# A change to a kernel

A Trainium2 kernel in raw Bass. Each change is traced through the code before it is run; then its result is given, and at the end why.

## The inputs

From the reference program:

~~~python
D_MODEL = 2048
BATCH = 1
SEQ = 256
DEPTH = 1
DEC_BATCH = 8
DEC_SEQ = 1
PAST_LEN = 2048
PAGE_SIZE = 128
N_HEADS = 8
HEAD_DIM = 64
V_DIM = 2 * HEAD_DIM
ATTN_QK_WIDTH = N_HEADS * 2 * HEAD_DIM
ATTN_V_WIDTH = N_HEADS * V_DIM
SSM_WIDTH = D_MODEL // 2
SSM_GROUP = 16
N_GROUPS = SSM_WIDTH // SSM_GROUP
STATE_DIM = 64
D_FF = 5504
CONV_W = 3
NUM_BUCKETS = 32
MAX_EXACT = NUM_BUCKETS // 2
MAX_DISTANCE = 128
Q_BLOCK = 128
LN_EPS = 1e-5
NEG_INF = -1e30
Q_END = ATTN_QK_WIDTH
K_END = 2 * ATTN_QK_WIDTH
V_END = K_END + ATTN_V_WIDTH
U_END = V_END + SSM_WIDTH
GA_END = U_END + D_MODEL
IN_WIDTH = GA_END + D_MODEL
kernel_name = 'diffattn_s5_gated_convffn_deepnorm_step'
~~~

The reference program's inputs, by name, type and shape:

~~~text
x_prompt: float32 [1, 256, 2048]
x_sample: float32 [8, 1, 2048]
cache_k: float32 [1, 160, 128, 8, 2, 64]
cache_v: float32 [1, 160, 128, 8, 128]
state_ssm_re: float32 [1, 8, 64, 64]
state_ssm_im: float32 [1, 8, 64, 64]
state_conv: float32 [1, 8, 2, 11008]
page_table: int32 [8, 16]
rel_bias: float32 [32, 8]
w_in: float32 [1, 2048, 8192]
lambda_q1: float32 [1, 64]
lambda_k1: float32 [1, 64]
lambda_q2: float32 [1, 64]
lambda_k2: float32 [1, 64]
subln_g: float32 [1, 128]
ssm_a_re: float32 [1, 64, 64]
ssm_a_im: float32 [1, 64, 64]
ssm_log_dt: float32 [1, 64]
ssm_b_re: float32 [1, 64, 64, 16]
ssm_b_im: float32 [1, 64, 64, 16]
ssm_c_re: float32 [1, 64, 16, 64]
ssm_c_im: float32 [1, 64, 16, 64]
ssm_d: float32 [1, 1024]
w_glu: float32 [1, 1024, 1024]
w_proj_attn: float32 [1, 1024, 2048]
w_proj_ssm: float32 [1, 1024, 2048]
w_out: float32 [1, 2048, 2048]
ln1_g: float32 [1, 2048]
ln1_b: float32 [1, 2048]
w_up: float32 [1, 2048, 11008]
conv_w: float32 [1, 3, 11008]
conv_b: float32 [1, 11008]
w_down: float32 [1, 5504, 2048]
ln2_g: float32 [1, 2048]
ln2_b: float32 [1, 2048]
~~~

## The kernel

This version passes the check below. Parts that the changes do not touch are left out, as marked.

~~~python
from contextlib import ExitStack
import numpy as np
import concourse.bass as bass
from concourse import mybir
ALU = mybir.AluOpType
ACT = mybir.ActivationFunctionType
AX = mybir.AxisListType
F32 = mybir.dt.float32
I32 = mybir.dt.int32
P = 128
D = 2048
T = 256
B = 8
N = T + B
H = 8
HD = 64
PAGES = 16
POOL_PAGES = 160
KW = H * 2 * HD
SW = 1024
G = 64
S = 64
C = 16
PAIRS = G // 2
FF = 5504
FT = FF // P
KT = D // P
HT = SW // P
NB = 32
SLOTS = 4
DOWN_A = 22
DOWN_B = FT - DOWN_A
ALPHA = 2.0 ** 0.25
EPS = 1e-5
LAM_INIT = 0.2
MASK = -1e30
PI = float(np.pi)
TWO_PI_DOWN = 6.2831845
MEAN_SHIFT = 1.0 / D
TOEP = 383
OH_TOEP, OH_PAGE, OH_NEW = 0, 384, 384 + PAGES * P
OH_COLS = OH_NEW + B * P
# ... lines 43 to 60 left out
def wait(eng, sem, value):
    if isinstance(value, int) and value <= 0:
        return
    eng.wait_ge(sem, value)
class Chain:
    def __init__(self, eng, sem):
        self.eng, self.sem, self.base, self.n = eng, sem, 0, 0
    def did(self, ins):
        ins.then_inc(self.sem, 1)
        self.n += 1
        return self.n
    def wait(self, n=None):
        wait(self.eng, self.sem, self.base + (self.n if n is None else n))
    def enter(self, i, first, per):
        self.outer, self.per = self.base + self.n, per
        self.base, self.n = self.outer + (i - first) * per, 0
    def leave(self, turns):
        assert self.n == self.per, (self.n, self.per)
        self.base, self.n = self.outer + turns * self.per, 0
def build(nc, a, out, scratch):
    with ExitStack() as ctx:
        def sb(name, cols, dt=F32, rows=P):
            return ctx.enter_context(nc.sbuf_tensor(name, [rows, cols], dt))
        def sem(name):
            return ctx.enter_context(nc.semaphore(name))
        w_in, w_glu, w_pa, w_ps, w_out, w_up, w_down = (
            a[name][0] for name in ("w_in", "w_glu", "w_proj_attn", "w_proj_ssm", "w_out", "w_up", "w_down"))
        ring = sb("weight_ring", SLOTS * KT * P)
        xt = sb("x_t", KT * N)
        big = sb("big", FT * N)
        gd = sb("gates_or_down", SLOTS * DOWN_A * P)
        mm = sb("matrices_or_merged", KT * N)
        att = sb("att", H * N)
        yg = sb("ssm_y", HT * N)
        c_rows = sb("c_rows", 2 * HT * P)
        conv_state = sb("conv_state_t", 2 * FT * 2 * B)
        conv_par = sb("conv_par", 4 * 2 * FT)
        par_rows = sb("parameter_rows", 4 * P)
        ln_par = sb("ln_par", 4 * KT)
        kv_new = sb("kv_new", 2 * KW)
        q_s = sb("q_sample", H * B)
        x0_rows = sb("x0_rows", 4 * P)
        x0 = sb("x0", 4 * P)
        xf = sb("x_final", 2 * 9 * PAIRS)
        ln_rows = xf[:, 0:4 * P]
        ident = sb("ident", P)
        ones = sb("ones", P)
        mean_w = sb("mean_w", P)
        v_mean_w = sb("v_mean_w", P)
        small = sb("small", 592)
        bias_pg = sb("bias_pages", PAGES * H)
        bias_nw = sb("bias_new", B * H)
        scan_par = sb("scan_par", 7 * PAIRS)
        score, prob = mm[:, KW:KW + 272], mm[:, KW + 272:KW + 544]
        page_no = sb("page_numbers", B * PAGES, I32, rows=1)
        multiples_i = q_s[:, 0:32].bitcast(I32)
        bank = [ctx.enter_context(nc.psum_tensor(f"bank{i}", [P, 512], F32)) for i in range(8)]
        def slot(j, kt):
            return ring[:, (j * KT + kt) * P:(j * KT + kt + 1) * P]
        def slot3(j, k0, k1):
            return ring[:, (j * KT + k0) * P:(j * KT + k1) * P].rearrange("p (k m) -> p k m", m=P)
        def down_slot(j, kt):
            return gd[:, (j * DOWN_A + kt) * P:(j * DOWN_A + kt + 1) * P]
        def xtile(k):
            return xt[:, k * N:(k + 1) * N]
        x3 = xt[:, :].rearrange("p (k n) -> p k n", n=N)
# ... lines 127 to 130 left out
        q_all = big[:, 10 * KW:11 * KW]
        st_rows = gd[0:2 * B, 0:2 * FF]
        k_new, v_new = kv_new[:, 0:KW], kv_new[:, KW:2 * KW]
        gate = gd[:, 0:2 * KT * N]
        merged = mm
        diag_q = mm[:, 0:KW]
        o_rows = c_rows[0:16, 0:KW]
        hid = big
        def cutter(tensor, start, end):
            at = [start]
            def cut(cols):
                at[0] += cols
                assert at[0] <= end
                return tensor[:, at[0] - cols:at[0]]
            return cut
        gcut = cutter(gd, 0, SLOTS * DOWN_A * P)
        bias = gcut(H * 384)
        u_all = gcut(HT * N)
        q_t, k_t, v_t, u_t = gcut(N), gcut(N), gcut(N), gcut(N)
# ... lines 150 to 159 left out
        mst = bcut(512)
        ang = bcut(2048)
        MT = mm[:, 0:HT * 512].rearrange("p (t c) -> p t c", t=HT)
        fcut = cutter(att, 0, H * N)
        acc = [fcut(N) for _ in range(4)]
        th = [fcut(N) for _ in range(2)]
        up10 = fcut(40)
        up_rows = yg[0:10, 0:512]
        cent_sq = c_rows[:, 0:4 * N]
        std_sb = yg[:, 512:512 + N]
        def sems(*names):
            return [sem(n) for n in names]
        ring_in = sems(*(f"weights_in{j}" for j in range(SLOTS)))
        down_in = sems(*(f"down_in{j}" for j in range(4)))
        k_in = sems(*(f"k_in{j}" for j in range(4)))
        v_in = sems(*(f"v_in{j}" for j in range(4)))
        xs_in, tab_in, par_in, st_in = sems("x_in", "table_in", "params_in", "state_in")
        rows_in, b_in, c_in, x0_in, page_in = sems("scan_rows_in", "b_in", "c_in", "x0_in", "pages_in")
        toep_out, toep_in = sems("toeplitz_out", "toeplitz_in")
        kv_stored, out_stored, upr_stored, y_stored = sems("kv_stored", "out_stored", "up_rows_stored", "y_stored")
# ... lines 180 to 185 left out
        slot_done, z_read, zv_read = sems("m_tiles_done", "m_tiles_read_by_act", "m_tiles_read_by_dve")
# ... lines 187 to 201 left out
        sq_ready, ms_done, root_ready, att_ready, glu_t, ssm_ready, merged_ready, r_ready = sems(
            "squares_ready", "mean_squares", "roots_ready", "att_ready", "glu_tanh", "ssm_ready", "merged_ready",
            "residual_ready")
        mean_done, cent_ready, csq_ready, var_done, std_ready, norm_ready, h_ready = sems(
            "mean_done", "centred", "centred_squares", "var_done", "std_ready", "normalised", "h_ready")
        tap0, tap_done, th_ready, th_used, hid_ready = sems("tap0", "taps_done", "tanh_ready", "tanh_used", "hidden_ready")
        upt_done, upt_read, down_used, yt_done, yt_read = sems(
            "up_rows_transposed", "up_rows_copied", "down_slots_used", "y_transposed", "y_copied")
        block = ctx.enter_context(nc.Block())
        L1, L2 = 4 * H, 8 * H
        GLU, PROJ, OUT = L2 + HT, L2 + HT + KT, L2 + HT + 2 * KT
        UP = OUT + 2 * FT
        @block.sync
        def _(sp):
            def load_slot(n, j, *parts):
                wait(sp, slot_done, n - SLOTS + 1)
                k0 = 0
                for w, rows, col in parts:
                    src = w[0:rows, bass.ds(col, P)].rearrange("(k p) m -> p k m", p=P)
                    sp.dma_start(slot3(j, k0, k0 + rows // P), src).then_inc(ring_in[j], 16)
                    k0 += rows // P
# ... lines 223 to 319 left out
            with sp.Fori(0, HT // 4) as i:
                for j in range(4):
                    load_slot(L2 + 4 * i + j, j, (w_glu, SW, i * 4 * P + j * P))
            with sp.Fori(0, KT // 4) as i:
                for j in range(4):
                    load_slot(GLU + 4 * i + j, j, (w_pa, SW, i * 4 * P + j * P), (w_ps, SW, i * 4 * P + j * P))
            with sp.Fori(0, KT // 4) as i:
                for j in range(4):
                    load_slot(PROJ + 4 * i + j, j, (w_out, D, i * 4 * P + j * P))
            def load_up(n, pairs):
                for q in range(pairs):
                    load_slot(OUT + 4 * n + 2 * q, 2 * q, (w_up, D, n * 2 * P + q * P))
                    load_slot(OUT + 4 * n + 2 * q + 1, 2 * q + 1, (w_up, D, FF + n * 2 * P + q * P))
            def store_up(n, pairs):
                sp.wait_ge(upt_read, n + 1)
                for v in range(2):
                    rows = up_rows.rearrange("r (q v m) -> r v q m", q=2, v=2)[:, v, 0:pairs, :]
                    cols = bass.ds(v * FF + n * 2 * P, pairs * P)
                    sp.dma_start(out["conv_prompt"][:, cols].rearrange("r (q m) -> r q m", m=P),
                                 rows[0:2]).then_inc(upr_stored, 16)
                    sp.dma_start(out["conv_sample"][0, :, 1, cols].rearrange("r (q m) -> r q m", m=P),
                                 rows[2:10]).then_inc(upr_stored, 16)
            load_up(0, 2)
            with sp.Fori(1, FT // 2) as n:
                load_up(n, 2)
                store_up(n - 1, 2)
            load_up(FT // 2, 1)
            store_up(FT // 2 - 1, 2)
            def load_down(n):
                for m in range(2):
                    for h, (k0, k1) in enumerate(((0, DOWN_A), (DOWN_A, FT))):
                        j = 2 * m + h
                        wait(sp, down_used, 4 * n + j - 3)
                        dst = gd[:, j * DOWN_A * P:(j * DOWN_A + k1 - k0) * P].rearrange("p (k m) -> p k m", m=P)
                        src = w_down[k0 * P:k1 * P, bass.ds(n * 2 * P + m * P, P)].rearrange("(k p) m -> p k m", p=P)
                        sp.dma_start(dst, src).then_inc(down_in[j], 16)
            load_down(0)
            store_up(FT // 2, 1)
            with sp.Fori(1, KT // 2) as n:
                load_down(n)
            for c in range(3):
                sp.wait_ge(yt_read, 4 * c + 4)
                rows = big[:, c * D:(c + 1) * D]
                if c < 2:
# ... lines 364 to 435 left out
                                          bass.bass_isa.ReduceOp.max).then_inc(gmax_ready, 1)
            for b in range(B):
                score_products(b)
        @block.tensor
        def _(pe):
            def transpose(dst, src):
                k = src.shape[0]
                return pe.transpose(dst, src, ident[0:k, 0:k])
# ... lines 444 to 507 left out
            def m_tile(j, dst, arrived, rhs):
                pe.wait_ge(ring_in[j], arrived)
                k_tiles = len(rhs)
                for k in range(k_tiles):
                    last = pe.matmul(dst[:, 0:N], slot(j, k), rhs[k], start=(k == 0), stop=(k == k_tiles - 1))
                last.then_inc(slot_done, 1)
# ... lines 514 to 670 left out
                for j in range(4):
                    pe.wait_ge(z_read, L2 + 4 * i + j - 1)
                    m_tile(j, bank[j % 2], 16 * (2 * H + i + 1), y_tiles)
            branch_tiles = ([att[:, k * N:(k + 1) * N] for k in range(HT)], [big[:, k * N:(k + 1) * N] for k in range(HT)])
            pe.wait_ge(z_read, GLU)
            pe.wait_ge(att_ready, 1)
            pe.wait_ge(ssm_ready, HT)
            def proj(i):
                for j in range(4):
                    wait(pe, zv_read, 4 * i + j - 1)
                    pe.wait_ge(ring_in[j], 16 * (2 * H + 2) + 32 * (i + 1))
                    for s in range(2):
                        for k in range(HT):
                            last = pe.matmul(bank[2 * s + j % 2][:, 0:N], slot(j, s * HT + k), branch_tiles[s][k],
                                             start=(k == 0), stop=(k == HT - 1))
                    last.then_inc(slot_done, 1)
            proj(0)
            with pe.Fori(1, 4) as i:
                proj(i)
            def mean_tile(n):
                return pe.matmul(bank[6][:, 0:N], mean_w[:, :], xtile(n), start=(n == 0), stop=(n == KT - 1))
            out_base = 16 * (2 * H + 2) + 32 * 4
            for n in range(KT):
                j = n % 4
                pe.wait_ge(zv_read, KT + n - 1)
                pe.wait_ge(ring_in[j], out_base + 16 * (n // 4 + 1))
                for k in range(KT):
                    if n == 0:
                        pe.wait_ge(merged_ready, k + 1)
                    last = pe.matmul(bank[n % 2][:, 0:N], slot(j, k), merged[:, k * N:(k + 1) * N],
                                     start=(k == 0), stop=(k == KT - 1))
                last.then_inc(slot_done, 1)
                if n:
                    pe.wait_ge(zv_read, KT + n)
                    mean_tile(n - 1)
            pe.wait_ge(zv_read, 2 * KT)
            mean_tile(KT - 1).then_inc(mean_done, 1)
            def variance(ln):
                for n in range(KT):
                    if n % 4 == 0:
                        pe.wait_ge(csq_ready, 4 * ln + n // 4 + 1)
                    last = pe.matmul(bank[7][:, 0:N], mean_w[:, :], big[:, n * N:(n + 1) * N], start=(n == 0),
                                     stop=(n == KT - 1))
                last.then_inc(var_done, 1)
            variance(0)
            up_base = out_base + 16 * 4
            def up_rows_out(n, pairs):
                pe.wait_ge(tap0, 4 * n + 2 * pairs)
                wait(pe, upt_read, n)
                for t in range(2 * pairs):
                    last = transpose(bank[4][0:10, t * P:(t + 1) * P], up10[:, t * 10:(t + 1) * 10])
                last.then_inc(upt_done, 1)
            def up(n, pairs, first=False):
                for t in range(2 * pairs):
                    pe.wait_ge(zv_read, 2 * KT + (0 if first else 4 * (n - 1) + t + 1))
                    pe.wait_ge(ring_in[t], up_base + 16 * (n + 1))
                    for k in range(KT):
                        if first and t == 0:
                            pe.wait_ge(h_ready, k + 1)
                        last = pe.matmul(bank[t][:, 0:N], slot(t, k), xtile(k), start=(k == 0), stop=(k == KT - 1))
                    last.then_inc(slot_done, 1)
                    if t == 0 and not first:
                        up_rows_out(n - 1, 2)
            up(0, 2, True)
            with pe.Fori(1, FT // 2) as n:
                up(n, 2)
            up(FT // 2, 1)
            down_base = 2 * KT + 2 * FT
            for n in range(KT):
                i, m = n // 2, n % 2
                pe.wait_ge(zv_read, down_base + max(0, n - 1))
                for h, (k0, k1) in enumerate(((0, DOWN_A), (DOWN_A, FT))):
                    pe.wait_ge(down_in[2 * m + h], 16 * (i + 1))
                    for k in range(k0, k1):
                        if n == 0:
                            pe.wait_ge(hid_ready, k + 1)
                        last = pe.matmul(bank[n % 2][:, 0:N], down_slot(2 * m + h, k - k0), hid[:, k * N:(k + 1) * N],
                                         start=(k == 0), stop=(k == FT - 1))
                    last.then_inc(down_used, 1)
                if n == 0:
                    up_rows_out(FT // 2, 1)
                if n:
                    pe.wait_ge(zv_read, down_base + n)
                    mean_tile(n - 1)
            pe.wait_ge(zv_read, down_base + KT)
# ... lines 756 to 768 left out
        def _(act):
# ... lines 770 to 901 left out
            for h in range(H):
                act.wait_ge(ms_done, h + 1)
                act.activation(sq[:, h * N:(h + 1) * N], bank[4 + h % 4][:, 0:N], ACT.Sqrt,
                               bias=small[:, 5:6]).then_inc(root_ready, 1)
            for j in range(HT):
                act.wait_ge(slot_done, L2 + j + 1)
                wait(act, ssm_ready, j - 1)
                act.activation(big[:, 4352 + (j % 2) * N:4352 + (j % 2 + 1) * N], bank[j % 2][:, 0:N], ACT.Tanh,
                               scale=0.25).then_inc(z_read, 1)
            def norm(ln):
                for g in range(4):
                    act.wait_ge(cent_ready, 4 * ln + g + 1)
                    act.activation(big[:, 4 * g * N:4 * (g + 1) * N], xt[:, 4 * g * N:4 * (g + 1) * N],
                                   ACT.Square).then_inc(csq_ready, 1)
                act.wait_ge(var_done, ln + 1)
                act.activation(std_sb, bank[7][:, 0:N], ACT.Sqrt, bias=small[:, 6:7]).then_inc(std_ready, 1)
                for k in range(KT):
                    act.wait_ge(norm_ready, 4 * ln + k // 4 + 1)
                    act.activation(xtile(k), xtile(k), ACT.Identity, scale=ln_par[:, 32 * ln + k:32 * ln + k + 1],
                                   bias=ln_par[:, 32 * ln + 16 + k:32 * ln + 17 + k]).then_inc(h_ready, 1)
            norm(0)
            def par(w, tile):
                return conv_par[:, bass.ds(w * 2 * FT + tile, 1)]
            def up_rows_copy(n, pairs):
                act.wait_ge(upt_done, n + 1)
                wait(act, upr_stored, 64 * n)
                copy(up_rows[:, 0:2 * pairs * P], bank[4][0:10, 0:2 * pairs * P]).then_inc(upt_read, 1)
            def up(n, pairs, first=False):
                for q in range(pairs):
                    wait(act, hid_ready, 2 * (n - 1) + q + 1)
                    for v in range(2):
                        t = 2 * q + v
                        tile = 2 * n + q + v * FT
                        act.wait_ge(slot_done, OUT + 4 * n + t + 1)
                        act.activation(acc[t], bank[t][:, 0:N], ACT.Identity, scale=par(2, tile), bias=par(3, tile))
                        if t == 0:
                            wait(act, upt_done, n)
                        copy(up10[:, t * 10:(t + 1) * 10], bank[t][:, T - 2:N]).then_inc(tap0, 1)
                    if q == 0 and not first:
                        up_rows_copy(n - 1, 2)
                    act.wait_ge(tap_done, 4 * n + 2 * q + 1)
                    act.activation(th[q], acc[2 * q], ACT.Tanh, scale=0.5).then_inc(th_ready, 1)
            up(0, 2, True)
            with act.Fori(1, FT // 2) as n:
                up(n, 2)
            up(FT // 2, 1)
            up_rows_copy(FT // 2, 1)
            norm(1)
        @block.vector
        def _(dve):
            ch = Chain(dve, dve_c)
            def row(k):
                return yg[0:PAIRS, k * P:(k + 1) * P]
            def link(ins):
                ch.did(ins)
                ch.wait()
# ... lines 958 to 1055 left out
                def par(k):
                    return scan_par[:, bass.ds(k * PAIRS + n, 1)]
# ... lines 1058 to 1208 left out
            sq = big[:, 2 * KW + 64:2 * KW + 64 + H * N]
            dve.wait_ge(root_ready, H)
            link(dve.reciprocal(sq, sq))
            dve.scalar_tensor_tensor(att[:, :], att[:, :], small[:, 30:31], sq, ALU.mult, ALU.mult).then_inc(att_ready, 1)
            for j in range(HT):
                dve.wait_ge(z_read, L2 + j + 1)
                dve.scalar_tensor_tensor(big[:, j * N:(j + 1) * N], big[:, 4352 + (j % 2) * N:4352 + (j % 2 + 1) * N],
                                         1.0, yg[:, j * N:(j + 1) * N], ALU.add, ALU.mult).then_inc(ssm_ready, 1)
            def merge(i):
                for j in range(4):
                    n = 4 * i + j
                    one, two = (big[:, 5000 + k * 2 * N + (j % 2) * N:5000 + k * 2 * N + (j % 2 + 1) * N] for k in range(2))
                    wait(dve, merged_ready, n - 1)
                    dve.wait_ge(slot_done, GLU + n + 1)
                    n1 = ch.did(dve.scalar_tensor_tensor(one, gate[:, bass.ds(n * N, N)], 1.0, bank[j % 2][:, 0:N],
                                                         ALU.add, ALU.mult))
                    dve.scalar_tensor_tensor(two, gate[:, bass.ds((KT + n) * N, N)], 1.0, bank[2 + j % 2][:, 0:N],
                                             ALU.add, ALU.mult).then_inc(zv_read, 1)
                    ch.wait(n1)
                    dve.wait_ge(zv_read, n + 1)
                    dve.scalar_tensor_tensor(merged[:, bass.ds(n * N, N)], two, 0.25, one, ALU.mult, ALU.add
                                             ).then_inc(merged_ready, 1)
            merge(0)
            with dve.Fori(1, 4) as i:
                ch.enter(i, 1, 4)
                merge(i)
            ch.leave(3)
            def residual(n, j, done, count):
                dve.wait_ge(done, count)
                tile = xt[:, bass.ds(n * N, N)]
                dve.scalar_tensor_tensor(tile, tile, 2 * ALPHA, bank[j % 2][:, 0:N], ALU.mult, ALU.add).then_inc(zv_read, 1)
            def norm(ln):
                dve.wait_ge(mean_done, ln + 1)
                for g in range(4):
                    c3 = x3[:, 4 * g:4 * g + 4, :]
                    dve.tensor_tensor(c3, c3, bank[6][:, 0:N].unsqueeze(1).to_broadcast([P, 4, N]),
                                      ALU.subtract).then_inc(cent_ready, 1)
                dve.wait_ge(std_ready, ln + 1)
                link(dve.reciprocal(std_sb, std_sb))
                for g in range(4):
                    c3 = x3[:, 4 * g:4 * g + 4, :]
                    dve.tensor_tensor(c3, c3, std_sb.unsqueeze(1).to_broadcast([P, 4, N]), ALU.mult).then_inc(norm_ready, 1)
            with dve.Fori(0, KT // 4) as n:
                for j in range(4):
                    residual(4 * n + j, j, slot_done, PROJ + 4 * n + j + 1)
            norm(0)
            state3 = conv_state[:, :].rearrange("p (t b i) -> p t b i", b=B, i=2)
            def up(n, pairs):
                for q in range(pairs):
                    for v in range(2):
                        t = 2 * q + v
                        tile = 2 * n + q + v * FT
                        y, ps = acc[t], bank[t]
                        def par(w):
                            return conv_par[:, bass.ds(w * 2 * FT + tile, 1)]
                        def old(i):
                            return state3[:, bass.ds(tile, 1), :, i].rearrange("p o b -> p (o b)")
                        dve.wait_ge(tap0, 4 * n + t + 1)
                        n1 = ch.did(dve.scalar_tensor_tensor(y[:, 1:T], ps[:, 0:T - 1], par(1), y[:, 1:T], ALU.mult, ALU.add))
                        n2 = ch.did(dve.scalar_tensor_tensor(y[:, T:N], old(1), par(1), y[:, T:N], ALU.mult, ALU.add))
                        ch.wait(n1)
                        dve.scalar_tensor_tensor(y[:, 2:T], ps[:, 0:T - 2], par(0), y[:, 2:T], ALU.mult, ALU.add
                                                 ).then_inc(zv_read, 1)
                        ch.wait(n2)
                        dve.scalar_tensor_tensor(y[:, T:N], old(0), par(0), y[:, T:N], ALU.mult, ALU.add
                                                 ).then_inc(tap_done, 1)
                    dve.wait_ge(th_ready, 2 * n + q + 1)
                    link(dve.scalar_tensor_tensor(th[q], th[q], 1.0, acc[2 * q], ALU.add, ALU.mult))
                    dve.wait_ge(tap_done, 4 * n + 2 * q + 2)
                    dve.tensor_tensor(hid[:, bass.ds((2 * n + q) * N, N)], th[q], acc[2 * q + 1], ALU.mult
                                      ).then_inc(hid_ready, 1)
            up(0, 2)
            with dve.Fori(1, FT // 2) as n:
                ch.enter(n, 1, 10)
                up(n, 2)
            ch.leave(FT // 2 - 1)
            up(FT // 2, 1)
            with dve.Fori(0, KT // 4) as n:
                for j in range(4):
                    residual(4 * n + j, j, down_used, 8 * n + 2 * j + 2)
            norm(1)
            for c in range(3):
                rows = min(P, N - c * P)
# ... lines 1292 to 1296 left out
_OUTS = [
# ... lines 1298 to 1310 left out
def kernel(**inputs):
# ... lines 1312 to 1317 left out
    for name, array in named.items():
        arrays[f"in_{name}"] = array
        args[name] = nc.dram_tensor(f"in_{name}", array.shape, mybir.dt.from_np(array.dtype), kind="ExternalInput").ap()
    for name, shape, _ in _OUTS:
        outs[name] = nc.dram_tensor(f"out_{name}", shape, F32, kind="ExternalOutput").ap()
    scratch = nc.dram_tensor("toeplitz_rows", (H, P, 384), F32, kind="Internal").ap()
# ... lines 1324 to 1327 left out
~~~

## The check

Each version is built for the chip and then run in the instruction-level simulator with its race detector on. The run must end, and the outputs must be finite and agree with the reference within bounds. A version can fail by a data race, a semaphore race, a deadlock, NaN or inf, wrong values, a read of memory that it has not written, or a refusal by the build. The simulator fills memory that was never written with NaN and refuses most reads of bytes that still belong to an earlier tile.

## Change 1, to the kernel above

~~~diff
--- before.py
+++ after.py
@@ -7,6 +7,7 @@
 AX = mybir.AxisListType
 F32 = mybir.dt.float32
 I32 = mybir.dt.int32
+F32R = mybir.dt.float32r
 P = 128
 D = 2048
 T = 256
@@ -28,8 +29,7 @@
 HT = SW // P
 NB = 32
 SLOTS = 4
-DOWN_A = 22
-DOWN_B = FT - DOWN_A
+DOWN_PARTS = ((0, 16), (16, 32), (32, FT))
 ALPHA = 2.0 ** 0.25
 EPS = 1e-5
 LAM_INIT = 0.2
@@ -86,41 +86,55 @@
         w_in, w_glu, w_pa, w_ps, w_out, w_up, w_down = (
             a[name][0] for name in ("w_in", "w_glu", "w_proj_attn", "w_proj_ssm", "w_out", "w_up", "w_down"))
         ring = sb("weight_ring", SLOTS * KT * P)
-        xt = sb("x_t", KT * N)
-        big = sb("big", FT * N)
-        gd = sb("gates_or_down", SLOTS * DOWN_A * P)
-        mm = sb("matrices_or_merged", KT * N)
-        att = sb("att", H * N)
-        yg = sb("ssm_y", HT * N)
-        c_rows = sb("c_rows", 2 * HT * P)
         conv_state = sb("conv_state_t", 2 * FT * 2 * B)
         conv_par = sb("conv_par", 4 * 2 * FT)
-        par_rows = sb("parameter_rows", 4 * P)
         ln_par = sb("ln_par", 4 * KT)
-        kv_new = sb("kv_new", 2 * KW)
-        q_s = sb("q_sample", H * B)
-        x0_rows = sb("x0_rows", 4 * P)
-        x0 = sb("x0", 4 * P)
-        xf = sb("x_final", 2 * 9 * PAIRS)
-        ln_rows = xf[:, 0:4 * P]
         ident = sb("ident", P)
         ones = sb("ones", P)
         mean_w = sb("mean_w", P)
         v_mean_w = sb("v_mean_w", P)
         small = sb("small", 592)
+        page_no = sb("page_numbers", B * PAGES, I32, rows=1)
+        def overlay(*parts):
+            with ExitStack() as stage:
+                placed = [stage.enter_context(nc.sbuf_tensor(name, [P, cols], F32)) for name, cols in parts]
+            return [t for t, (name, _) in zip(placed, parts) if not name.startswith("skip")]
+        GATES = 2 * KT * N
+        s_lo, m_hi, m_lo, a_hi, w_hi, a_lo, w_lo, s_hi = overlay(
+            ("skip_x_gates", KT * N + GATES), ("ssm_lo", HT * N), ("skip1", 704), ("merged_hi", KT * N),
+            ("merged_lo", KT * N), ("att_hi", HT * N), ("skip2", 888), ("weights_hi", 2 * KT * P), ("skip3", 32),
+            ("att_lo", HT * N), ("skip4", HT * N), ("weights_lo", 2 * KT * P), ("ssm_hi", HT * N))
+        h_hi, hid_hi, hid_lo, h_lo, late = overlay(
+            ("h_hi", KT * N), ("hidden_hi", FT * N), ("hidden_lo", FT * N), ("skip5", 4136), ("h_lo", KT * N),
+            ("skip_weights_lo", 2 * KT * P), ("ffn_scratch", 2144))
+        xt = sb("x_t", KT * N)
+        gd = sb("gates", 11264)
+        big = sb("big", FT * N)
+        mm = sb("matrices", KT * N)
+        att = sb("att", H * N)
+        yg = sb("ssm_y", HT * N)
+        c_rows = sb("c_rows", 2 * HT * P)
+        kv_new = sb("kv_new", 2 * KW)
+        par_rows = sb("parameter_rows", 4 * P)
+        x0_rows = sb("x0_rows", 4 * P)
+        x0 = sb("x0", 4 * P)
+        xf = sb("x_final", 2 * 9 * PAIRS)
+        q_s = sb("q_sample", H * B)
+        scan_par = sb("scan_par", 7 * PAIRS)
         bias_pg = sb("bias_pages", PAGES * H)
         bias_nw = sb("bias_new", B * H)
-        scan_par = sb("scan_par", 7 * PAIRS)
+        ln_rows = xf[:, 0:4 * P]
         score, prob = mm[:, KW:KW + 272], mm[:, KW + 272:KW + 544]
-        page_no = sb("page_numbers", B * PAGES, I32, rows=1)
         multiples_i = q_s[:, 0:32].bitcast(I32)
         bank = [ctx.enter_context(nc.psum_tensor(f"bank{i}", [P, 512], F32)) for i in range(8)]
         def slot(j, kt):
             return ring[:, (j * KT + kt) * P:(j * KT + kt + 1) * P]
         def slot3(j, k0, k1):
             return ring[:, (j * KT + k0) * P:(j * KT + k1) * P].rearrange("p (k m) -> p k m", m=P)
-        def down_slot(j, kt):
-            return gd[:, (j * DOWN_A + kt) * P:(j * DOWN_A + kt + 1) * P]
+        def rounded(t, k, width=N):
+            return t[:, k * width:(k + 1) * width].bitcast(F32R)
+        def weight(t, m, k):
+            return rounded(t, (m % 2) * KT + k, P)
         def xtile(k):
             return xt[:, k * N:(k + 1) * N]
         x3 = xt[:, :].rearrange("p (k n) -> p k n", n=N)
@@ -131,11 +145,9 @@
         q_all = big[:, 10 * KW:11 * KW]
         st_rows = gd[0:2 * B, 0:2 * FF]
         k_new, v_new = kv_new[:, 0:KW], kv_new[:, KW:2 * KW]
-        gate = gd[:, 0:2 * KT * N]
-        merged = mm
+        gate = gd[:, 0:GATES]
         diag_q = mm[:, 0:KW]
         o_rows = c_rows[0:16, 0:KW]
-        hid = big
         def cutter(tensor, start, end):
             at = [start]
             def cut(cols):
@@ -143,7 +155,7 @@
                 assert at[0] <= end
                 return tensor[:, at[0] - cols:at[0]]
             return cut
-        gcut = cutter(gd, 0, SLOTS * DOWN_A * P)
+        gcut = cutter(gd, 0, 11264)
         bias = gcut(H * 384)
         u_all = gcut(HT * N)
         q_t, k_t, v_t, u_t = gcut(N), gcut(N), gcut(N), gcut(N)
@@ -160,17 +172,18 @@
         mst = bcut(512)
         ang = bcut(2048)
         MT = mm[:, 0:HT * 512].rearrange("p (t c) -> p t c", t=HT)
-        fcut = cutter(att, 0, H * N)
+        fcut = cutter(late, 0, 2144)
         acc = [fcut(N) for _ in range(4)]
         th = [fcut(N) for _ in range(2)]
         up10 = fcut(40)
-        up_rows = yg[0:10, 0:512]
-        cent_sq = c_rows[:, 0:4 * N]
-        std_sb = yg[:, 512:512 + N]
+        up_rows = fcut(512)[0:10]
+        std_sb = acc[0]
+        h_tmp = [acc[1], acc[2], acc[3], th[0]]
         def sems(*names):
             return [sem(n) for n in names]
+        wh_ready, wh_used, wl_ready, hn_ready = sems("weights_hi_ready", "weights_hi_used", "weights_lo_ready",
+                                                     "h_unsplit_ready")
         ring_in = sems(*(f"weights_in{j}" for j in range(SLOTS)))
-        down_in = sems(*(f"down_in{j}" for j in range(4)))
         k_in = sems(*(f"k_in{j}" for j in range(4)))
         v_in = sems(*(f"v_in{j}" for j in range(4)))
         xs_in, tab_in, par_in, st_in = sems("x_in", "table_in", "params_in", "state_in")
@@ -205,16 +218,20 @@
         mean_done, cent_ready, csq_ready, var_done, std_ready, norm_ready, h_ready = sems(
             "mean_done", "centred", "centred_squares", "var_done", "std_ready", "normalised", "h_ready")
         tap0, tap_done, th_ready, th_used, hid_ready = sems("tap0", "taps_done", "tanh_ready", "tanh_used", "hidden_ready")
-        upt_done, upt_read, down_used, yt_done, yt_read = sems(
-            "up_rows_transposed", "up_rows_copied", "down_slots_used", "y_transposed", "y_copied")
+        upt_done, upt_read, yt_done, yt_read = sems(
+            "up_rows_transposed", "up_rows_copied", "y_transposed", "y_copied")
         block = ctx.enter_context(nc.Block())
         L1, L2 = 4 * H, 8 * H
         GLU, PROJ, OUT = L2 + HT, L2 + HT + KT, L2 + HT + 2 * KT
         UP = OUT + 2 * FT
+        SPLIT_UP, SPLIT_DOWN = OUT - GLU, UP - GLU
         @block.sync
         def _(sp):
-            def load_slot(n, j, *parts):
-                wait(sp, slot_done, n - SLOTS + 1)
+            def load_slot(n, j, *parts, split=False):
+                if split:
+                    sp.wait_ge(wl_ready, n - SLOTS - GLU + 1)
+                else:
+                    wait(sp, slot_done, n - SLOTS + 1)
                 k0 = 0
                 for w, rows, col in parts:
                     src = w[0:rows, bass.ds(col, P)].rearrange("(k p) m -> p k m", p=P)
@@ -320,16 +337,20 @@
             with sp.Fori(0, HT // 4) as i:
                 for j in range(4):
                     load_slot(L2 + 4 * i + j, j, (w_glu, SW, i * 4 * P + j * P))
+            def load_proj(i, split=True):
+                for j in range(4):
+                    load_slot(GLU + 4 * i + j, j, (w_pa, SW, i * 4 * P + j * P), (w_ps, SW, i * 4 * P + j * P),
+                              split=split)
+            load_proj(0, False)
+            with sp.Fori(1, KT // 4) as i:
+                load_proj(i)
             with sp.Fori(0, KT // 4) as i:
                 for j in range(4):
-                    load_slot(GLU + 4 * i + j, j, (w_pa, SW, i * 4 * P + j * P), (w_ps, SW, i * 4 * P + j * P))
-            with sp.Fori(0, KT // 4) as i:
-                for j in range(4):
-                    load_slot(PROJ + 4 * i + j, j, (w_out, D, i * 4 * P + j * P))
+                    load_slot(PROJ + 4 * i + j, j, (w_out, D, i * 4 * P + j * P), split=True)
             def load_up(n, pairs):
                 for q in range(pairs):
-                    load_slot(OUT + 4 * n + 2 * q, 2 * q, (w_up, D, n * 2 * P + q * P))
-                    load_slot(OUT + 4 * n + 2 * q + 1, 2 * q + 1, (w_up, D, FF + n * 2 * P + q * P))
+                    load_slot(OUT + 4 * n + 2 * q, 2 * q, (w_up, D, n * 2 * P + q * P), split=True)
+                    load_slot(OUT + 4 * n + 2 * q + 1, 2 * q + 1, (w_up, D, FF + n * 2 * P + q * P), split=True)
             def store_up(n, pairs):
                 sp.wait_ge(upt_read, n + 1)
                 for v in range(2):
@@ -345,18 +366,14 @@
                 store_up(n - 1, 2)
             load_up(FT // 2, 1)
             store_up(FT // 2 - 1, 2)
-            def load_down(n):
-                for m in range(2):
-                    for h, (k0, k1) in enumerate(((0, DOWN_A), (DOWN_A, FT))):
-                        j = 2 * m + h
-                        wait(sp, down_used, 4 * n + j - 3)
-                        dst = gd[:, j * DOWN_A * P:(j * DOWN_A + k1 - k0) * P].rearrange("p (k m) -> p k m", m=P)
-                        src = w_down[k0 * P:k1 * P, bass.ds(n * 2 * P + m * P, P)].rearrange("(k p) m -> p k m", p=P)
-                        sp.dma_start(dst, src).then_inc(down_in[j], 16)
-            load_down(0)
+            with sp.Fori(0, KT // 4) as i:
+                for o in range(12):
+                    k0, k1 = DOWN_PARTS[o % 3]
+                    j = (UP + o) % SLOTS
+                    sp.wait_ge(wl_ready, i * 12 + SPLIT_DOWN + o - SLOTS + 1)
+                    src = w_down[k0 * P:k1 * P, bass.ds(i * 4 * P + o // 3 * P, P)].rearrange("(k p) m -> p k m", p=P)
+                    sp.dma_start(slot3(j, 0, k1 - k0), src).then_inc(ring_in[j], 16)
             store_up(FT // 2, 1)
-            with sp.Fori(1, KT // 2) as n:
-                load_down(n)
             for c in range(3):
                 sp.wait_ge(yt_read, 4 * c + 4)
                 rows = big[:, c * D:(c + 1) * D]
@@ -436,6 +453,21 @@
                                           bass.bass_isa.ReduceOp.max).then_inc(gmax_ready, 1)
             for b in range(B):
                 score_products(b)
+            def low(m, off, k_tiles):
+                pool.wait_ge(wh_ready, m + 1)
+                pool.wait_ge(slot_done, GLU + m - 1)
+                cols = slice((off % 2) * KT * P, (off % 2) * KT * P + k_tiles * P)
+                pool.tensor_tensor(w_lo[:, cols].bitcast(F32R), slot3(off % SLOTS, 0, k_tiles).rearrange("p k m -> p (k m)"),
+                                   w_hi[:, cols], ALU.subtract).then_inc(wl_ready, 1)
+            with pool.Fori(0, SPLIT_DOWN // 4) as i:
+                for j in range(4):
+                    low(4 * i + j, j, KT)
+            for j in range(SPLIT_DOWN % 4):
+                low(SPLIT_DOWN - SPLIT_DOWN % 4 + j, j, KT)
+            with pool.Fori(0, KT // 4) as i:
+                for o in range(12):
+                    k0, k1 = DOWN_PARTS[o % 3]
+                    low(12 * i + SPLIT_DOWN + o, SPLIT_DOWN + o, k1 - k0)
         @block.tensor
         def _(pe):
             def transpose(dst, src):
@@ -671,35 +703,41 @@
                 for j in range(4):
                     pe.wait_ge(z_read, L2 + 4 * i + j - 1)
                     m_tile(j, bank[j % 2], 16 * (2 * H + i + 1), y_tiles)
-            branch_tiles = ([att[:, k * N:(k + 1) * N] for k in range(HT)], [big[:, k * N:(k + 1) * N] for k in range(HT)])
+            def products(m, off, sums):
+                pe.wait_ge(wh_ready, m + 1)
+                for dst, k0, highs, lows, start, _, ready in sums:
+                    for k in range(len(highs)):
+                        if ready is not None:
+                            pe.wait_ge(*ready(k))
+                        pe.matmul(dst[:, 0:N], weight(w_hi, off, k0 + k), highs[k], start=start and k == 0, stop=False)
+                        last = pe.matmul(dst[:, 0:N], weight(w_hi, off, k0 + k), lows[k], start=False, stop=False)
+                last.then_inc(wh_used, 1)
+                pe.wait_ge(wl_ready, m + 1)
+                for dst, k0, highs, _, _, stop, _ in sums:
+                    for k in range(len(highs)):
+                        last = pe.matmul(dst[:, 0:N], weight(w_lo, off, k0 + k), highs[k], start=False,
+                                         stop=stop and k == len(highs) - 1)
+                last.then_inc(slot_done, 1)
+            def tiles(t, k0, k1):
+                return [rounded(t, k) for k in range(k0, k1)]
+            branches = [(tiles(a_hi, 0, HT), tiles(a_lo, 0, HT)), (tiles(s_hi, 0, HT), tiles(s_lo, 0, HT))]
             pe.wait_ge(z_read, GLU)
             pe.wait_ge(att_ready, 1)
             pe.wait_ge(ssm_ready, HT)
             def proj(i):
                 for j in range(4):
                     wait(pe, zv_read, 4 * i + j - 1)
-                    pe.wait_ge(ring_in[j], 16 * (2 * H + 2) + 32 * (i + 1))
-                    for s in range(2):
-                        for k in range(HT):
-                            last = pe.matmul(bank[2 * s + j % 2][:, 0:N], slot(j, s * HT + k), branch_tiles[s][k],
-                                             start=(k == 0), stop=(k == HT - 1))
-                    last.then_inc(slot_done, 1)
+                    products(4 * i + j, j, [(bank[2 * s + j % 2], s * HT, *branches[s], True, True, None) for s in range(2)])
             proj(0)
             with pe.Fori(1, 4) as i:
                 proj(i)
             def mean_tile(n):
                 return pe.matmul(bank[6][:, 0:N], mean_w[:, :], xtile(n), start=(n == 0), stop=(n == KT - 1))
-            out_base = 16 * (2 * H + 2) + 32 * 4
+            m_parts = tiles(m_hi, 0, KT), tiles(m_lo, 0, KT)
             for n in range(KT):
-                j = n % 4
                 pe.wait_ge(zv_read, KT + n - 1)
-                pe.wait_ge(ring_in[j], out_base + 16 * (n // 4 + 1))
-                for k in range(KT):
-                    if n == 0:
-                        pe.wait_ge(merged_ready, k + 1)
-                    last = pe.matmul(bank[n % 2][:, 0:N], slot(j, k), merged[:, k * N:(k + 1) * N],
-                                     start=(k == 0), stop=(k == KT - 1))
-                last.then_inc(slot_done, 1)
+                products(KT + n, n, [(bank[n % 2], 0, *m_parts, True, True,
+                                      (lambda k: (merged_ready, k + 1)) if n == 0 else None)])
                 if n:
                     pe.wait_ge(zv_read, KT + n)
                     mean_tile(n - 1)
@@ -713,7 +751,7 @@
                                      stop=(n == KT - 1))
                 last.then_inc(var_done, 1)
             variance(0)
-            up_base = out_base + 16 * 4
+            h_parts = tiles(h_hi, 0, KT), tiles(h_lo, 0, KT)
             def up_rows_out(n, pairs):
                 pe.wait_ge(tap0, 4 * n + 2 * pairs)
                 wait(pe, upt_read, n)
@@ -723,12 +761,8 @@
             def up(n, pairs, first=False):
                 for t in range(2 * pairs):
                     pe.wait_ge(zv_read, 2 * KT + (0 if first else 4 * (n - 1) + t + 1))
-                    pe.wait_ge(ring_in[t], up_base + 16 * (n + 1))
-                    for k in range(KT):
-                        if first and t == 0:
-                            pe.wait_ge(h_ready, k + 1)
-                        last = pe.matmul(bank[t][:, 0:N], slot(t, k), xtile(k), start=(k == 0), stop=(k == KT - 1))
-                    last.then_inc(slot_done, 1)
+                    products(4 * n + SPLIT_UP + t, t, [(bank[t], 0, *h_parts, True, True,
+                                                        (lambda k: (h_ready, k + 1)) if first and t == 0 else None)])
                     if t == 0 and not first:
                         up_rows_out(n - 1, 2)
             up(0, 2, True)
@@ -737,18 +771,13 @@
             up(FT // 2, 1)
             down_base = 2 * KT + 2 * FT
             for n in range(KT):
-                i, m = n // 2, n % 2
                 pe.wait_ge(zv_read, down_base + max(0, n - 1))
-                for h, (k0, k1) in enumerate(((0, DOWN_A), (DOWN_A, FT))):
-                    pe.wait_ge(down_in[2 * m + h], 16 * (i + 1))
-                    for k in range(k0, k1):
-                        if n == 0:
-                            pe.wait_ge(hid_ready, k + 1)
-                        last = pe.matmul(bank[n % 2][:, 0:N], down_slot(2 * m + h, k - k0), hid[:, k * N:(k + 1) * N],
-                                         start=(k == 0), stop=(k == FT - 1))
-                    last.then_inc(down_used, 1)
-                if n == 0:
-                    up_rows_out(FT // 2, 1)
+                for part, (k0, k1) in enumerate(DOWN_PARTS):
+                    m = SPLIT_DOWN + 3 * n + part
+                    products(m, m, [(bank[n % 2], 0, tiles(hid_hi, k0, k1), tiles(hid_lo, k0, k1), part == 0, part == 2,
+                                     (lambda k: (hid_ready, k0 + k + 1)) if n == 0 else None)])
+                    if n == 0 and part == 0:
+                        up_rows_out(FT // 2, 1)
                 if n:
                     pe.wait_ge(zv_read, down_base + n)
                     mean_tile(n - 1)
@@ -903,11 +932,20 @@
                 act.wait_ge(ms_done, h + 1)
                 act.activation(sq[:, h * N:(h + 1) * N], bank[4 + h % 4][:, 0:N], ACT.Sqrt,
                                bias=small[:, 5:6]).then_inc(root_ready, 1)
+            def high(g, off, branch=False, k_tiles=KT):
+                g, j = g + off // SLOTS, off % SLOTS
+                base = 16 * (2 * H + 2)
+                act.wait_ge(ring_in[j], (g + 1) * 32 + base if branch else (g + 1) * 16 + base + 16 * 4)
+                wait(act, wh_used, 4 * g + j - 1)
+                act.activation(w_hi[:, (j % 2) * KT * P:(j % 2) * KT * P + k_tiles * P].bitcast(F32R),
+                               slot3(j, 0, k_tiles).rearrange("p k m -> p (k m)"), ACT.Copy).then_inc(wh_ready, 1)
             for j in range(HT):
                 act.wait_ge(slot_done, L2 + j + 1)
                 wait(act, ssm_ready, j - 1)
                 act.activation(big[:, 4352 + (j % 2) * N:4352 + (j % 2 + 1) * N], bank[j % 2][:, 0:N], ACT.Tanh,
                                scale=0.25).then_inc(z_read, 1)
+                if j >= HT - 2:
+                    high(0, j - HT + 2, True)
             def norm(ln):
                 for g in range(4):
                     act.wait_ge(cent_ready, 4 * ln + g + 1)
@@ -917,8 +955,21 @@
                 act.activation(std_sb, bank[7][:, 0:N], ACT.Sqrt, bias=small[:, 6:7]).then_inc(std_ready, 1)
                 for k in range(KT):
                     act.wait_ge(norm_ready, 4 * ln + k // 4 + 1)
-                    act.activation(xtile(k), xtile(k), ACT.Identity, scale=ln_par[:, 32 * ln + k:32 * ln + k + 1],
-                                   bias=ln_par[:, 32 * ln + 16 + k:32 * ln + 17 + k]).then_inc(h_ready, 1)
+                    if ln == 0:
+                        wait(act, h_ready, k - 3)
+                    act.activation(xtile(k) if ln else h_tmp[k % 4], xtile(k), ACT.Identity,
+                                   scale=ln_par[:, 32 * ln + k:32 * ln + k + 1],
+                                   bias=ln_par[:, 32 * ln + 16 + k:32 * ln + 17 + k]).then_inc(h_ready if ln else hn_ready, 1)
+            for j in range(2, 4):
+                high(0, j, True)
+            with act.Fori(1, 4) as g:
+                for j in range(4):
+                    high(g, j, True)
+            with act.Fori(4, 8) as g:
+                for j in range(4):
+                    high(g, j)
+            for j in range(2):
+                high(8, j)
             norm(0)
             def par(w, tile):
                 return conv_par[:, bass.ds(w * 2 * FT + tile, 1)]
@@ -932,6 +983,7 @@
                     for v in range(2):
                         t = 2 * q + v
                         tile = 2 * n + q + v * FT
+                        high(n + 8, t + 2)
                         act.wait_ge(slot_done, OUT + 4 * n + t + 1)
                         act.activation(acc[t], bank[t][:, 0:N], ACT.Identity, scale=par(2, tile), bias=par(3, tile))
                         if t == 0:
@@ -946,6 +998,15 @@
                 up(n, 2)
             up(FT // 2, 1)
             up_rows_copy(FT // 2, 1)
+            first = SPLIT_DOWN // 4
+            def high_down(i, o):
+                k0, k1 = DOWN_PARTS[o % 3]
+                high(3 * i + first, SPLIT_DOWN % 4 + o, k_tiles=k1 - k0)
+            with act.Fori(0, KT // 4 - 1) as i:
+                for o in range(2, 14):
+                    high_down(i, o)
+            for o in range(2, 12):
+                high_down(KT // 4 - 1, o)
             norm(1)
         @block.vector
         def _(dve):
@@ -1209,15 +1270,21 @@
             sq = big[:, 2 * KW + 64:2 * KW + 64 + H * N]
             dve.wait_ge(root_ready, H)
             link(dve.reciprocal(sq, sq))
-            dve.scalar_tensor_tensor(att[:, :], att[:, :], small[:, 30:31], sq, ALU.mult, ALU.mult).then_inc(att_ready, 1)
+            link(dve.scalar_tensor_tensor(att[:, :], att[:, :], small[:, 30:31], sq, ALU.mult, ALU.mult))
+            link(dve.tensor_copy(a_hi[:, :].bitcast(F32R), att[:, :]))
+            dve.tensor_tensor(a_lo[:, :].bitcast(F32R), att[:, :], a_hi[:, :], ALU.subtract).then_inc(att_ready, 1)
+            dve.wait_ge(out_stored, 9 * 16)
             for j in range(HT):
                 dve.wait_ge(z_read, L2 + j + 1)
-                dve.scalar_tensor_tensor(big[:, j * N:(j + 1) * N], big[:, 4352 + (j % 2) * N:4352 + (j % 2 + 1) * N],
-                                         1.0, yg[:, j * N:(j + 1) * N], ALU.add, ALU.mult).then_inc(ssm_ready, 1)
+                cols = slice(j * N, (j + 1) * N)
+                product = big[:, 4352 + (j % 2) * N:4352 + (j % 2 + 1) * N]
+                link(dve.scalar_tensor_tensor(product, product, 1.0, yg[:, cols], ALU.add, ALU.mult))
+                link(dve.tensor_copy(s_hi[:, cols].bitcast(F32R), product))
+                dve.tensor_tensor(s_lo[:, cols].bitcast(F32R), product, s_hi[:, cols], ALU.subtract).then_inc(ssm_ready, 1)
             def merge(i):
                 for j in range(4):
                     n = 4 * i + j
-                    one, two = (big[:, 5000 + k * 2 * N + (j % 2) * N:5000 + k * 2 * N + (j % 2 + 1) * N] for k in range(2))
+                    one, two = (yg[:, k * 2 * N + (j % 2) * N:k * 2 * N + (j % 2 + 1) * N] for k in range(2))
                     wait(dve, merged_ready, n - 1)
                     dve.wait_ge(slot_done, GLU + n + 1)
                     n1 = ch.did(dve.scalar_tensor_tensor(one, gate[:, bass.ds(n * N, N)], 1.0, bank[j % 2][:, 0:N],
@@ -1226,15 +1293,17 @@
                                              ALU.add, ALU.mult).then_inc(zv_read, 1)
                     ch.wait(n1)
                     dve.wait_ge(zv_read, n + 1)
-                    dve.scalar_tensor_tensor(merged[:, bass.ds(n * N, N)], two, 0.25, one, ALU.mult, ALU.add
-                                             ).then_inc(merged_ready, 1)
+                    link(dve.scalar_tensor_tensor(one, two, 0.25, one, ALU.mult, ALU.add))
+                    link(dve.tensor_copy(m_hi[:, bass.ds(n * N, N)].bitcast(F32R), one))
+                    dve.tensor_tensor(m_lo[:, bass.ds(n * N, N)].bitcast(F32R), one, m_hi[:, bass.ds(n * N, N)],
+                                      ALU.subtract).then_inc(merged_ready, 1)
             merge(0)
             with dve.Fori(1, 4) as i:
-                ch.enter(i, 1, 4)
+                ch.enter(i, 1, 12)
                 merge(i)
             ch.leave(3)
-            def residual(n, j, done, count):
-                dve.wait_ge(done, count)
+            def residual(n, j, count):
+                dve.wait_ge(slot_done, count)
                 tile = xt[:, bass.ds(n * N, N)]
                 dve.scalar_tensor_tensor(tile, tile, 2 * ALPHA, bank[j % 2][:, 0:N], ALU.mult, ALU.add).then_inc(zv_read, 1)
             def norm(ln):
@@ -1250,8 +1319,13 @@
                     dve.tensor_tensor(c3, c3, std_sb.unsqueeze(1).to_broadcast([P, 4, N]), ALU.mult).then_inc(norm_ready, 1)
             with dve.Fori(0, KT // 4) as n:
                 for j in range(4):
-                    residual(4 * n + j, j, slot_done, PROJ + 4 * n + j + 1)
+                    residual(4 * n + j, j, PROJ + 4 * n + j + 1)
             norm(0)
+            for k in range(KT):
+                dve.wait_ge(hn_ready, k + 1)
+                cols = slice(k * N, (k + 1) * N)
+                link(dve.tensor_copy(h_hi[:, cols].bitcast(F32R), h_tmp[k % 4]))
+                dve.tensor_tensor(h_lo[:, cols].bitcast(F32R), h_tmp[k % 4], h_hi[:, cols], ALU.subtract).then_inc(h_ready, 1)
             state3 = conv_state[:, :].rearrange("p (t b i) -> p t b i", b=B, i=2)
             def up(n, pairs):
                 for q in range(pairs):
@@ -1275,17 +1349,26 @@
                     dve.wait_ge(th_ready, 2 * n + q + 1)
                     link(dve.scalar_tensor_tensor(th[q], th[q], 1.0, acc[2 * q], ALU.add, ALU.mult))
                     dve.wait_ge(tap_done, 4 * n + 2 * q + 2)
-                    dve.tensor_tensor(hid[:, bass.ds((2 * n + q) * N, N)], th[q], acc[2 * q + 1], ALU.mult
+                    hidden = bass.ds((2 * n + q) * N, N)
+                    link(dve.tensor_tensor(th[q], th[q], acc[2 * q + 1], ALU.mult))
+                    link(dve.tensor_copy(hid_hi[:, hidden].bitcast(F32R), th[q]))
+                    dve.tensor_tensor(hid_lo[:, hidden].bitcast(F32R), th[q], hid_hi[:, hidden], ALU.subtract
                                       ).then_inc(hid_ready, 1)
             up(0, 2)
             with dve.Fori(1, FT // 2) as n:
-                ch.enter(n, 1, 10)
+                ch.enter(n, 1, 14)
                 up(n, 2)
             ch.leave(FT // 2 - 1)
             up(FT // 2, 1)
             with dve.Fori(0, KT // 4) as n:
+                ch.enter(n, 0, 4)
                 for j in range(4):
-                    residual(4 * n + j, j, down_used, 8 * n + 2 * j + 2)
+                    tile = bass.ds(4 * n * N + j * N, N)
+                    dve.wait_ge(slot_done, 12 * n + UP + 3 * j + 3)
+                    link(dve.scalar_tensor_tensor(xt[:, tile], h_hi[:, tile], 2 * ALPHA, bank[j % 2][:, 0:N], ALU.mult, ALU.add))
+                    dve.scalar_tensor_tensor(xt[:, tile], h_lo[:, tile], 2 * ALPHA, xt[:, tile], ALU.mult, ALU.add
+                                             ).then_inc(zv_read, 1)
+            ch.leave(KT // 4)
             norm(1)
             for c in range(3):
                 rows = min(P, N - c * P)
~~~

### Trace

1. Hunks in order.
- Constants: `F32R` added; `DOWN_A/B` become `DOWN_PARTS` (16, 16, 11 k-tiles).
- SBUF: a nested `overlay` enters and leaves its tensors, so that two overlays and the later plain tensors (`xt`, `gd`, `big`, `mm`, ...) share addresses; `gd` stays 11264 wide; FFN scratch moves to `late`.
- Semaphores: `wh_ready`, `wh_used`, `wl_ready`, `hn_ready` added; `down_in`, `down_used` removed.
- sync: ring reloads wait `wl_ready`; down weights go through the ring.
- Pool: `low` writes `w_lo`. PE: `products`, three matmuls per k-tile. ACT: `high` writes `w_hi`; norm 0 writes `h_tmp`. DVE: splits of att, ssm, merged, h and hidden; new chain counts; new residual.

2. Address map, in columns from the base E where the overlay starts. N=264, KT*N=4224, HT*N=2112, GATES=8448, FT*N=11352.
Plain tensors: xt 0–4224; gd 4224–15488; big 15488–26840; mm 26840–31064; att 31064–33176; yg 33176–35288; c_rows 35288–37336; kv_new 37336–39384; par_rows 39384–39896; x0_rows –40408; x0 –40920; xf (576) –41496; q_s (64) –41560; scan_par (224) –41784; bias_pg (128) –41912; bias_nw (64) –41976.
Overlay 1: skip 0–12672; s_lo 12672–14784; skip1 –15488; m_hi 15488–19712; m_lo –23936; a_hi –26048; skip2 –26936; w_hi 26936–31032; skip3 –31064; a_lo 31064–33176; skip4 –35288; w_lo 35288–39384; s_hi 39384–41496.
Overlay 2: h_hi 0–4224?

3. Overlay 2: h_hi 4224 columns from 0, so it coincides with `xt`; hid_hi 4224–15576; hid_lo 15576–26928; skip5 4136 –31064; h_lo 31064–35288; skip_weights_lo –39384; late 39384–41528. So h_hi is xt, h_lo covers att (a_lo) and yg, late covers s_hi plus 32 columns of q_s. hid_lo ends at 26928, below w_hi at 26936. The placement is deliberate.

4. Space. Columns below E: ring 8192, conv_state 2*43*16=1376, conv_par 344, ln_par 64, ident, ones, mean_w, v_mean_w 512, small 592, page_no 128: 11208. The total is 11208+41976=53184 columns, or 212736 bytes. The limit is about 208 KiB. It fits. Before: ring 8192, xt 4224, big 11352, gd 11264, mm 4224, att and yg 4224, c_rows 2048, conv_state 1376, conv_par 344, par_rows 512, ln_par 64, kv_new 2048, q_s 64, x0_rows and x0 1024, xf 576, 512, small 592, 128+64+224, page_no 128: also 53184. Same sum, and it built.

5. Operands. PE float32r matmul takes both operands as bitcasts of tiles written under `.bitcast(F32R)`, so rounding is by the producer. The float32r writers are ACT Copy, DVE copy, DVE and Pool subtract, all in SBUF. `w_hi[:, cols]` is read as fp32 by Pool: legal. M=128, N=264 stays within one bank.

6. Semaphores in `high`. For proj, g=0..3: ring count base 16*18=288, +32(g+1). The old value was 16*(2H+2)+32(i+1): equal. For g=4..7: (g+1)*16+288+64; at g=4, 432; old out_base 288+128=416, +16=432. Good. Up, n=0: g=8, 496; old up_base 480+16. Good. Down: SPLIT_UP=32, SPLIT_DOWN=32+86=118; first=29, 118%4=2; o=0 is slot 2, m=118. UP+o modulo 4: OUT=64+8+32=104, UP=190, 190%4=2. Agrees. Slot 2 at g=29: 16*30+352; slots 2,3 held up tiles g=8..28, so next is g=29. Good.

7. Which `high` calls run? `high(8,0)`, `high(8,1)` before norm 0; in up, `high(n+8, t+2)`: n=0 gives 2,3,4,5 → slots 2,3 of g 8 and 0,1 of g 9. n=20 gives up to g 29 slot 1, m=117. up(21,1): t=0,1 give g 29 slots 2,3, m=118,119, the down's o=0,1, with k_tiles=16 (parts 0 and 1 are 16). Then o=2..13 per trip; the last 2..11: total 2+36+10=48. `high_down(0,2)`: g=29, off=2+2=4 → g 30 slot 0, m=120, k=11. Correct; o=12 is part 0. o=13%3=1. Good.

8. Deadlock in ACT at n=21? `high` of m=118 needs its DMA. sync: load_up(21,1) fills m=116,117, then store_up(20,2) waits `upt_read` 21, which ACT does in up(21) after `high(29,2)` and `high(29,3)`. The loop order is t=0: high(29,2) first, before `up_rows_copy(20,2)`. high(29,2) waits for slot 2's DMA for m=118, which sync issues only after `store_up(FT // 2 - 1, 2)`. That store waits `sp.wait_ge(upt_read, n + 1)` = 21, incremented by `up_rows_copy(20,2)` in ACT up(21), after both highs. Does the cycle occur at ordinary n? At n, ACT needs m=34+4n..37+4n: slots 2,3 of load_up(n) and slots 0,1 of load_up(n+1).

9. Trip n=1: ACT up(1) runs high(9,2), high(9,3) (from load_up(1)), then `up_rows_copy(0,2)` at q=0 end. sync's trip 1 does load_up(1) then store_up(0), then load_up(2). high(10,0) comes at q=1, t=2, after up_rows_copy(0). So the ordinary trip is free. At n=21, the slots 2,3 are not in load_up(21,1), which loads slots 0 and 1 only: pairs=1 gives q=0. Slots 2,3 of g 29 belong to the down loop, issued after `store_up(FT // 2 - 1, 2)`.

10. The counter-check: is `upt_read` 21 reachable elsewhere? Increments come from up_rows_copy(n-1,2) in up(n), n=1..20, giving copies 0..19, count 20, at the end of n=20. Copy 20 makes 21, inside up(21). store_up(20,2) waits 21. sync reads `load_up(FT // 2, 1)`, `store_up(FT // 2 - 1, 2)`, then the down loop. ACT, in order, is at `act.wait_ge(ring_in[j], ...)` with slot 2 value 30*16+352=832. Slot 2's count before down is 29*16+352=816 (loads g through 28). No other DMA increments `ring_in[2]`. Both queues wait on each other for ever.

11. The later store deserves the same question: `store_up(FT // 2, 1)` follows all 48 down loads in sync, while PE `up_rows_out(21,1)` and ACT `up_rows_copy` precede high_down; the loads need only `wl_ready`. That place does not block.

12. Races that could fire earlier. `m_hi`/`m_lo` cover big 0–8448, and s_hi covers par_rows, x0_rows, x0 and xf; `dve.wait_ge(out_stored, 9 * 16)` guards the stores from par_rows and x0_rows. w_hi on mm is written by ACT at j=6; mm's last matmul reads precede `slot_done` on the `w_glu` tiles in PE order. w_lo covers c_rows and kv_new; Pool's `low(0)` waits `wh_ready` 1, after j=6's `slot_done`; the o_rows and kv stores' waits are in left-out lines. a_hi covers big 8448–10560: `sq` at big 2112+... is 2*1024+64=2112 to 4224, disjoint; the tanh temporaries at 4352–4880 fall in m_lo, whose first merged write comes later in DVE order.

13. gate (gd 0–8448 = 4224–12672) stays below s_lo. Merge temps in yg are disjoint from h_lo until norm 0. h_hi is xt: tile k is read by ACT before `hn_ready` k+1, then overwritten by DVE; PE's mean reads of xt ended before `mean_done`. In norm 1, `big` 4224 columns of squares fall on hid_lo, after every down matmul. The `std_sb = acc[0]` scratch and `h_tmp` are separate tiles. ch counts: merge 3 per tile, 12; up 2*(4+3)=14; down 4: all match.

14. The certain fault is the hang at n=21: ACT's prefetch of the first down tiles precedes the copy that releases the sync queue to load them. It needs no timing; nothing printed before it is shown to fail, though some early overlay reuse rests on left-out lines. The forecast is a deadlock.

Verdict before the run: it deadlocks (chance of passing: 4 in 100).

### Result

The version failed with a data race.

~~~text
RaceCondition: Single-core race (core 0)
WRITE(weights_hi) without proper synchronization with prior op READ(weights_hi) which is Pool instruction #382, but this WRITE is only synchronized with Pool instructions through #380.
Prior Instruction I-2904 :  PL TensorTensor wait:S[m_tiles_done]>=R[Pool_tmp_2901] out=[dt.float32r@weights_lo_set:[[4096, 128], [1, 2048]]] in=[dt.float32@weight_ring_set:[[8192, 128], [1, 2048]], dt.float32@weights_hi_set:[[4096, 128], [1, 2048]]] op=AluOpType.subtract  update:S[weights_lo_ready]++1
Current Instruction I-8995 : ACT Activation wait:S[weights_hi_used]>=1 out=[dt.float32r@weights_hi_set:[[4096, 128], [1, 2048]]] in=[dt.float32@weight_ring_set+4096:[[8192, 128], [1, 2048]], 0, 1, 0] func=ActivationFunctionType.Copy  update:S[weights_hi_ready]++1
~~~

## Trying a fix

The message names ACT's Copy into `weights_hi` with `weights_hi_used` >= 1, so `4 * g + j - 1` = 1 and the tile is m=2. The prior operation is Pool's subtract in `low`, which reads the same half for m=0. `wait(act, wh_used, 4 * g + j - 1)` in `high` counts only PE's first two products; PE increments `wh_used` whether or not Pool has read `w_hi`. A half has two readers, so the rewrite also has to wait until `low(m - 2)` is done: `wl_ready` >= m - 1. Adding that in `high` covers every tile. PE's own reads stay covered by `wh_used`. Behind this race stands the deadlock of steps 8 to 10: `high(29, 2)` precedes `up_rows_copy(20, 2)`. The last two prefetches therefore have to follow `up(FT // 2, 1)`, yet precede `up_rows_copy(FT // 2, 1)`, because PE makes its transposes after product 118.

~~~diff
--- before.py
+++ after.py
@@ -938,4 +938,5 @@
                 act.wait_ge(ring_in[j], (g + 1) * 32 + base if branch else (g + 1) * 16 + base + 16 * 4)
                 wait(act, wh_used, 4 * g + j - 1)
+                wait(act, wl_ready, 4 * g + j - 1)
                 act.activation(w_hi[:, (j % 2) * KT * P:(j % 2) * KT * P + k_tiles * P].bitcast(F32R),
                                slot3(j, 0, k_tiles).rearrange("p k m -> p (k m)"), ACT.Copy).then_inc(wh_ready, 1)
@@ -984,5 +985,6 @@
                         t = 2 * q + v
                         tile = 2 * n + q + v * FT
-                        high(n + 8, t + 2)
+                        if pairs == 2:
+                            high(n + 8, t + 2)
                         act.wait_ge(slot_done, OUT + 4 * n + t + 1)
                         act.activation(acc[t], bank[t][:, 0:N], ACT.Identity, scale=par(2, tile), bias=par(3, tile))
@@ -998,4 +1000,6 @@
                 up(n, 2)
             up(FT // 2, 1)
+            for t in range(2):
+                high(FT // 2 + 8, t + 2)
             up_rows_copy(FT // 2, 1)
             first = SPLIT_DOWN // 4
~~~

Both readers of a `w_hi` half are now counted. The new wait closes no cycle: `low(m - 2)` needs `high` of m-2 and PE's tile m-4, both earlier. The moved calls keep the order m=118, 119, 120 and let copy 20 release the sync queue. No chain count or space total changes. The remaining risk is another race among the overlays, some of whose earlier users are in left-out lines, or a numerical bound; passing is somewhat more likely than not. Chance of passing: 66 in 100.

The patched version passed the check.

The passing run confirms the three hunks together. The hang was never run, no hunk was tested alone, and the patched version was not run on a chip. The new wait cures the race, counting exactly m - 1 subtractions. The fix gives up the prefetch of m=118 and 119 inside `up(FT // 2, 1)`. "have to follow" is too strong: these calls need only follow copy 20, or sync could load both tiles before `store_up(FT // 2 - 1, 2)`. Only m=118 must precede copy 21.

## Why change 1 failed

A reuse of a buffer must be ordered after every reader's last read; PE's count can pass while Pool is still subtracting. The rule comes from the code and the message. The Trainium skill's architecture page says engines run in parallel and that unsynchronised access to the same memory is a real hazard, so a chip could get a wrong `w_lo` (not run). The passing kernel had no `w_hi`; in its printed lines PE was the only reader of the ring, and `slot_done` followed its last matmul.

The trace in hindsight. Step 6, titled for the semaphores in `high`, counted only `ring_in` and never tested `wait(act, wh_used, 4 * g + j - 1)`. Step 12 looked at the first write of `w_hi` and at `low(0)`, but not at the first reuse. Step 5 had named Pool as a reader of `w_hi`, but only to call the read legal; no step asked whether `high` waits for it.

Step 14's "nothing printed before it is shown to fail" is therefore false. The hang of steps 8 to 10 holds in the printed order, but it lies far later and was not run. In the patched version ACT makes copy 20 before it asks for m=118, so sync can go on to the down loads.

Step 13 puts all the squares on `hid_lo`; the first 88 columns (15488 to 15576) lie on `hid_hi`, harmless after the down matmuls.

To carry over. When a change adds a reused buffer that more than one engine reads, check from its first reuse on (here m=2) that the write is ordered after the completion of each reader. A wait on one reader's count is enough only if that count in turn implies that the others are done.
